# A change to a kernel

A Trainium2 kernel in Tile. Each change is traced through the code before it is run; then its result is given, and at the end why.

## The inputs

From the reference program:

~~~python
D_MODEL = 2048
BATCH = 1
SEQ = 512
DEPTH = 1
D_A = D_MODEL // 2
HEAD_SIZE = 64
N_HEADS_A = D_A // HEAD_SIZE
LORA_W = 64
LORA_A = 64
D_B = D_MODEL // 2
CONV_GROUPS = 16
CONV_WIDTH = 3
N_BRANCH = 2
RMS_EPS = 1e-6
GN_EPS = 64e-5
COLS_A = 3 * D_A + LORA_W + LORA_A
OFF_ZA = COLS_A
OFF_B = OFF_ZA + D_A
OFF_GATE = OFF_B + 4 * D_B
N_IN = OFF_GATE + N_BRANCH * D_MODEL
kernel_name = "hybrid_rwkv7_shortconv_gated_merge"
_drawn_inputs = setup_inputs
def setup_inputs(seed: int = 0) -> dict:
    key = jax.random.key(seed)
    ks = jax.random.split(key, 24)
    L, D = DEPTH, D_MODEL
    nrm = lambda k, s, sc: jax.random.normal(k, s, jnp.float32) * sc
    return {
        "x": nrm(ks[0], (BATCH, SEQ, D), 1.0),
        "c": nrm(ks[1], (BATCH, D), 1.0),
        "ada_w": nrm(ks[2], (L, D, 3 * D), 0.5 * D ** -0.5),
        "ada_b": nrm(ks[3], (L, 3 * D), 0.01),
        "pre_gain": 1.0 + nrm(ks[4], (L, D), 0.05),
        "post_gain": 1.0 + nrm(ks[5], (L, D), 0.05),
        "w_in": nrm(ks[6], (L, D, N_IN), D ** -0.5),
        "mu_shift": jax.random.uniform(ks[7], (L, COLS_A), jnp.float32),
        "w0": nrm(ks[8], (L, D_A), 1.0),
        "w2": nrm(ks[9], (L, LORA_W, D_A), 0.5 * LORA_W ** -0.5),
        "a0": nrm(ks[10], (L, D_A), 0.5),
        "a2": nrm(ks[11], (L, LORA_A, D_A), 0.5 * LORA_A ** -0.5),
        "k_k": 0.85 + nrm(ks[12], (L, D_A), 0.05),
        "k_a": 1.0 + nrm(ks[13], (L, D_A), 0.05),
        "r_k": nrm(ks[14], (L, N_HEADS_A, HEAD_SIZE), 0.1),
        "lnx_gain": 1.0 + nrm(ks[15], (L, D_A), 0.05),
        "lnx_bias": nrm(ks[16], (L, D_A), 0.01),
        "conv_w": nrm(ks[17], (L, CONV_WIDTH, D_B), CONV_WIDTH ** -0.5),
        "p_a": nrm(ks[18], (L, D_A, D), D_A ** -0.5),
        "p_b": nrm(ks[19], (L, D_B, D), D_B ** -0.5),
        "w_out": nrm(ks[20], (L, D, D), D ** -0.5),
    }
def setup_inputs(seed=0):
    import zlib
    import numpy as np
    out = dict(_drawn_inputs(seed))
    spreads = {}
    factors = {'ada_b': 4.421,
     'post_gain': 3.69,
     'w2': 3.985,
     'k_k': 36.959,
     'k_a': 4.656,
     'lnx_gain': 6.495,
     'lnx_bias': 51.062}
    for name, (base, spread) in spreads.items():
        noise = np.random.default_rng([zlib.crc32(name.encode()), seed]).standard_normal(out[name].shape)
        drawn = base * np.exp(spread * noise) if base else spread * noise
        out[name] = __import__('jax').numpy.asarray(drawn.astype(out[name].dtype))
    for name, factor in factors.items():
        out[name] = (out[name] * factor).astype(out[name].dtype)
    return out
~~~

## The kernel

This version passes the check below. Parts that the changes do not touch are left out, as marked.

~~~python
import math
from contextlib import ExitStack
import concourse.bass as bass
import concourse.tile as tile
from concourse import mybir
from concourse._compat import with_exitstack
F32 = mybir.dt.float32
F32R = mybir.dt.float32r
I32 = mybir.dt.int32
AF = mybir.ActivationFunctionType
ALU = mybir.AluOpType
PSUM = bass.MemoryType.PSUM
DRAM = bass.MemoryType.DRAM
P = 128
T = 512
D = 2048
KT = D // P
DA = 1024
NP = DA // P
NH = 2
HS = 64
C = 64
NC = T // C
HB = C // 2
RMS_EPS = 1e-6
GN_EPS = 64e-5
NQ = D // T
DECAY = math.exp(-0.5)
MAGIC = 0x5F3759DF
WAIT = dict(w=9.41, a=1.49, k=5.88, kk=8.64, g0=9.5, g=2.2, inv=80.0, p=2.0, y=2.0, t=1.3, z=1.3, u=2.0,
            s=4.4, n=25.0, b=12.0)
STEP = 0.66
URGENT = 3000
T_R, T_K, T_V, T_LORA, T_ZA, T_BG, T_CG, T_HB, T_ZB, T_GA, T_GB = 0, 8, 16, 24, 25, 33, 41, 49, 57, 65, 81
NT_IN = 97
PRM = {}
# ... lines 37 to 41 left out
NPRM = _n
NY = 3
NYC = 10
NM = 42
NGB, NGA = 16, 12
BANKS = dict(mm=2, pg=2, pc=2, py=1, sm=1)
NR = 4
NTMP = 7
RAW = 4
GROUPS = ((0, 1), (1, 1), (2, 2), (4, 4), (8, 4), (12, 4))
NX = 3
NXY = 0
FIRST = (T_R, T_K, T_V, T_LORA) + tuple(t + i for i in range(NX) for t in (T_CG, T_HB, T_BG, T_ZB))
ND = 8
NPE = 1
LOOK = 3
NADA = 12
AHEAD = 2
KPOOL = 4
KREST = 8
PMOD = 2
PSH = 1
ACOL = 20.0
ASTEP = 7.5
AACC = 5.5
JLATE = 8
ALATE = 10.0
AMOD = 4.0
@with_exitstack
def trunk(ctx: ExitStack, tc: tile.TileContext, xT_d, x_d, prm_d, ada1_d, ada2_d, rows_d, w_d, lora_d, pa_d, pb_d,
          wo_d, out_d):
    nc = tc.nc
    V, A, G, TE, S = nc.vector, nc.scalar, nc.gpsimd, nc.tensor, nc.sync
    cst = ctx.enter_context(tc.tile_pool(name="cst", bufs=1))
    hp = ctx.enter_context(tc.tile_pool(name="hp", bufs=1))
    wp = ctx.enter_context(tc.tile_pool(name="wp", bufs=1))
    ev = ctx.enter_context(tc.tile_pool(name="ev", bufs=1))
    yp = ctx.enter_context(tc.tile_pool(name="yp", bufs=NY))
    dp = ctx.enter_context(tc.tile_pool(name="dp", bufs=2, space=DRAM))
    psp = ctx.enter_context(tc.tile_pool(name="psp", bufs=1, space=PSUM))
    def bank(tag, name, n=T):
        return psp.tile([P, T], F32, tag=tag, bufs=BANKS[tag], name=name)[:, 0:n]
    def yslot(name, dt=F32, pool=yp):
        return pool.tile([P, T], dt, tag="ys", name=name)
    prm = cst.tile([P, NPRM], F32, name="prm")
    A.dma_start(prm, prm_d)
    def pc(name, i, n=1):
        o = PRM[name] + i
        return prm[:, o:o + n]
    ident = cst.tile([P, P], F32, name="ident")
    G.memset(ident, 1.0)
    G.affine_select(ident, ident, [[-1, P]], ALU.is_equal, 0.0, base=0, channel_multiplier=1)
    ones = cst.tile([P, C], F32, name="ones")
    G.memset(ones, 1.0)
    hsum = ev.tile([P, T], F32, tag="cv", bufs=1, name="hsum")[:, 0:P]
# ... lines 97 to 99 left out
    hsumr = cst.tile([P, P], F32R, name="hsumr")
    V.tensor_copy(hsumr, hsum)
    gmask = cst.tile([P, P], F32, name="gmask")
    G.memset(gmask, 1.0)
    for r0 in (0, C):
# ... lines 105 to 107 left out
    twoid = cst.tile([P, C], F32, name="twoid")
    V.tensor_copy(twoid[0:C, :], ident[0:C, 0:C])
    V.tensor_copy(twoid[C:P, :], ident[C:P, C:P])
    omu = cst.tile([P, 25], F32, name="omu")
    V.tensor_scalar(omu, pc("mu", 0, 25), -1.0, 1.0, ALU.mult, ALU.add)
    hw0 = cst.tile([P, 16], F32, name="hw0")
    V.tensor_scalar(hw0, pc("w0", 0, 16), 0.5, None, ALU.mult)
    oka = cst.tile([P, 8], F32, name="oka")
    V.tensor_scalar(oka, pc("ka", 0, 8), -1.0, 1.0, ALU.mult, ALU.add)
    def hslot(name, dt=F32R):
        return hp.tile([P, T], dt, tag="h", bufs=2 * KT, name=name)
    hH, hL = [None] * KT, [None] * KT
    def rsqrt(y, s, u, it=3):
        V.tensor_scalar(y.bitcast(I32), s.bitcast(I32), 1, None, ALU.logical_shift_right)
        V.tensor_scalar(y.bitcast(I32), y.bitcast(I32), -1, MAGIC, ALU.mult, ALU.add)
        for _ in range(it):
            V.tensor_tensor(u, y, y, ALU.mult)
            V.scalar_tensor_tensor(u, u, -0.5, s, ALU.mult, ALU.mult)
            V.scalar_tensor_tensor(y, u, 1.5, y, ALU.add, ALU.mult)
    def split(H, L, src, eng=G):
        A.activation(H, src, AF.Copy)
        eng.tensor_tensor(L, src, H.bitcast(F32), ALU.subtract)
    def quarter(src, name):
        raw = wp.tile([P, 4, P], F32, tag="raw", bufs=RAW, name=f"raw_{name}")
        S.dma_start(raw, src)
        H = wp.tile([P, 4, P], F32R, tag="wH", bufs=4, name=f"wH_{name}")
        L = wp.tile([P, 4, P], F32R, tag="wL", bufs=4, name=f"wL_{name}")
        split(H, L, raw)
        return H, L
    def three(ps, wH, wL, xH, xL, start, stop):
        TE.matmul(ps, wH, xH, start=start, stop=False)
        TE.matmul(ps, wH, xL, start=False, stop=False)
        TE.matmul(ps, wL, xH, start=False, stop=stop)
    def product(ps, src, rH, rL, name):
        n = len(rH)
        for q in range(n // 4):
            H, L = quarter(src(q), f"{name}_{q}")
            for i in range(4):
                k = 4 * q + i
                three(ps, H[:, i, :], L[:, i, :], rH[k], rL[k], k == 0, k == n - 1)
# ... lines 148 to 169 left out
    def evac_z(ps, name):
        th = ev.tile([P, T], F32, tag="th", bufs=1, name=f"th_{name}")
        A.activation(th, ps, AF.Tanh, scale=0.5)
        o = yslot(name)
        V.scalar_tensor_tensor(o, th, 1.0, ps, ALU.add, ALU.mult)
        return o
    cs = cst.tile([P, KT], F32, name="cs")
# ... lines 177 to 181 left out
    gp = mixers.enter_context(tc.tile_pool(name="gp", bufs=1 + NX))
    for i in range(1 + NX):
        g4 = gp.tile([P, 4, T], F32, tag="Gm", name=f"firsts{i}")
        first.update({t: g4[:, k, :] for k, t in enumerate(FIRST[4 * i:4 * i + 4])})
    yb_s = dp.tile([NP, P, T], F32, tag="yb", bufs=1, name="yb_s")
    hold = {}
    def use_cg(i, ps):
        cg = ev.tile([P, T], F32, tag="cv", bufs=1, name=f"cg{i}")
        A.activation(cg, ps, AF.Copy)
        hold["cg", i] = cg
    def use_hb(i, ps):
        u = ev.tile([P, T], F32, tag="u", bufs=1, name=f"u{i}")
        V.tensor_tensor(u, ps, hold.pop(("cg", i)), ALU.mult)
        v = ev.tile([P, T], F32, tag="cv", bufs=1, name=f"cv{i}")
        A.activation(v, u, AF.Copy, scale=pc("cw", 16 + i))
        V.scalar_tensor_tensor(v[:, 1:T], u[:, 0:T - 1], pc("cw", 8 + i), v[:, 1:T], ALU.mult, ALU.add)
        V.scalar_tensor_tensor(v[:, 2:T], u[:, 0:T - 2], pc("cw", i), v[:, 2:T], ALU.mult, ALU.add)
        hold["cv", i] = v
    def use_bg(i, ps):
        V.tensor_tensor(hold["cv", i], ps, hold["cv", i], ALU.mult)
    def use_zb(i, ps):
        yb = evac_z(ps, f"yb{i}")
        V.scalar_tensor_tensor(yb, hold.pop(("cv", i)), 0.5, yb, ALU.mult, ALU.mult)
        S.dma_start(yb_s[i], yb)
    USES = ((T_CG, use_cg), (T_HB, use_hb), (T_BG, use_bg), (T_ZB, use_zb))
    with tc.tile_pool(name="ap", bufs=1) as ap:
# ... lines 208 to 210 left out
        cpad = ap.tile([P, KT, 32], F32, name="cpad")
        G.memset(cpad, 0.0)
        V.tensor_copy(cpad[:, :, 0:1], cs.unsqueeze(2))
        ab1 = ap.tile([P, KT], F32, name="ab1")
        V.tensor_scalar(ab1, pc("ab", KT, KT), 1.0, None, ALU.add)
        ada, accs, ready, found = {}, {}, set(), []
        def part(j, kk):
            return ada[j][kk // 4][:, kk % 4, :], cs[:, kk:kk + 1]
        def fetch(j):
            ada[j] = [ap.tile([P, 4, 2 * P], F32, tag="ada", bufs=NADA, name=f"ada{j}_{i}") for i in range(4)]
            for i in (2, 3, 0, 1):
                S.dma_start(ada[j][i], ada1_d[j][:, 4 * i:4 * i + 4, :])
        def columns(j):
            nd = ND if j >= NPE else 0
            p4 = bank("sm", f"p4_{j}", 2 * P)
            order = list(range(8, KT)) + list(range(nd, 8))
            for i, kk in enumerate(order):
                if i == 8:
                    yield
                g = 32 * (i % 4)
                TE.matmul(p4[g:g + 32, :], cpad[:, kk, :], part(j, kk)[0], start=(i < 4), stop=(i >= len(order) - 4),
                          tile_position=(0, g))
            acc = [ap.tile([P, 2 * P], F32, tag=f"acc{i}", bufs=3, name=f"acc{j}_{i}") for i in range(2 if nd else 1)]
            accs[j] = acc[0]
            if nd:
                for kk in range(nd):
                    t = acc[(kk + 1) % 2]
                    if kk < 2:
                        V.tensor_scalar(t, *part(j, kk), None, ALU.mult)
                    else:
                        V.scalar_tensor_tensor(t, *part(j, kk), t, ALU.mult, ALU.add)
                V.tensor_tensor(acc[0], acc[0], acc[1], ALU.add)
                V.tensor_tensor(acc[0], acc[0], p4, ALU.add)
            else:
                V.tensor_copy(acc[0], p4)
        def modulate(j):
            pm = bank("py", f"pm{j}", 2)
            for i in range(2):
                TE.matmul(pm[:, i:i + 1], accs[j][:, i * P:(i + 1) * P], ones[:, 0:1], start=True, stop=True)
            md = ap.tile([P, 2], F32, tag="md", bufs=2, name=f"md{j}")
            V.tensor_scalar(md[:, 1:2], pm[:, 1:2], ab1[:, j:j + 1], pc("pre", j), ALU.add, ALU.mult)
            V.tensor_tensor(md[:, 0:1], pm[:, 0:1], pc("ab", j), ALU.add)
            xs = ap.tile([P, T], F32, tag="t", bufs=3, name=f"xs{j}")
            V.scalar_tensor_tensor(xs, xT[j], md[:, 1:2], found[0], ALU.mult, ALU.mult)
            hH[j], hL[j] = hslot(f"hH{j}"), hslot(f"hL{j}")
            A.activation(hH[j], xs, AF.Identity, bias=md[:, 0:1])
            V.scalar_tensor_tensor(hL[j], xs, md[:, 0:1], hH[j].bitcast(F32), ALU.add, ALU.subtract)
        blocks = [(k0, n, FIRST[t0:t0 + 4 // n]) for k0, n in GROUPS for t0 in range(0, len(FIRST), 4 // n)
                  if k0 < KREST or t0 < 4]
        loaded = []
        def load():
            if len(loaded) == len(blocks):
                return
            k0, n, ts = blocks[len(loaded)]
            nm = f"{k0}_{ts[0]}"
            raw = wp.tile([P, 4, P], F32, tag="raw", bufs=RAW, name=f"fraw{nm}")
            ts = sorted(ts)
            step = ts[1] - ts[0] if n < 4 else 1
            (S if len(loaded) < AHEAD else A).dma_start(
                raw.rearrange("p (i k) c -> p i k c", k=n),
                w_d[ts[0]:ts[-1] + 1:step, k0 // 4, :, k0 % 4:k0 % 4 + n, :].rearrange("i p k c -> p i k c"))
            H = wp.tile([P, 4, P], F32R, tag="wH", bufs=4, name=f"fH{nm}")
            L = wp.tile([P, 4, P], F32R, tag="wL", bufs=4, name=f"fL{nm}")
            split(H, L, raw)
            loaded.append((H, L, {t: n * i for i, t in enumerate(ts)}))
        fetch(0)
        for _ in range(AHEAD):
# ... lines 278 to 280 left out
        def rms():
            pss = bank("py", "pss")
            for k in range(KT):
                sq = ap.tile([P, T], F32, tag="t", bufs=3, name=f"sq{k}")
# ... lines 285 to 287 left out
            sums = ap.tile([P, T], F32, tag="t", bufs=3, name="sums")
            A.activation(sums, pss, AF.Copy)
            yield
            pst = bank("pc", "pst", 4)
            for i in range(4):
                TE.matmul(pst[:, i:i + 1], sums[:, i * P:(i + 1) * P], ones[:, 0:1], start=True, stop=True)
            yield
            with tc.high_priority():
                ms = ap.tile([P, 3, 4], F32, name="ms")
                V.tensor_scalar(ms[:, 0], pst, 1.0 / (32 * D), RMS_EPS, ALU.mult, ALU.add)
                rsqrt(ms[:, 1], ms[:, 0], ms[:, 2])
                rsb = ap.tile([P, 4, P], F32, tag="t", bufs=3, name="rsb")
                V.tensor_copy(rsb, ms[:, 1].unsqueeze(2).to_broadcast([P, 4, P]))
                psr = bank("py", "psr").rearrange("p (a b) -> p a b", a=4)
                for i in range(4):
                    TE.matmul(psr[:, i, :], rsb[:, i, :], ident, start=True, stop=True)
                rstd = ap.tile([P, T], F32, name="rstd")
                V.tensor_copy(rstd, psr.rearrange("p a b -> p (a b)"))
                found.append(rstd)
        def firsts():
            for b, (k0, n, ts) in enumerate(blocks):
                H, L, at = loaded[b]
                load()
                for t in ts:
                    ps = bank(("mm", "pg", "pc")[FIRST.index(t) % 3], f"fps{k0}_{t}")
                    for k in range(n):
                        while k0 + k not in ready:
                            yield True
                        three(ps, H[:, at[t] + k, :], L[:, at[t] + k, :], hH[k0 + k], hL[k0 + k], k == 0, k == n - 1)
                        yield
                    if 0 < k0 <= KPOOL and FIRST.index(t) % PMOD < PSH:
                        s = ap.tile([P, T], F32, tag="s", bufs=2, name=f"fs{k0}_{t}")
                        A.activation(s, ps, AF.Copy)
                        G.tensor_tensor(first[t], first[t], s, ALU.add)
                    elif k0:
                        V.tensor_tensor(first[t], ps, first[t], ALU.add)
                    else:
                        A.activation(first[t], ps, AF.Copy)
        start = {}
        for j in range(KT):
            start["c", j] = ACOL + ASTEP * j - (2.0 if j < NPE else 0)
            start["m", j] = start["c", j] + (AACC if j < JLATE else ALATE)
            start["h", j] = start["m", j] + AMOD
        todo = sorted(start, key=lambda e: start[e])
        todo.remove(("c", 0))
        now, stream = start[todo[0]], firsts()
        with tc.manual_schedule(engines={mybir.EngineType.PE}):
            with tc.high_priority(offset=URGENT // 2):
                c0, r0 = columns(0), rms()
                for g in (r0, r0, c0, c0, r0):
                    next(g, None)
            fetch(LOOK)
            while stream or todo:
                while todo and (start[todo[0]] <= now or not stream):
                    what, j = todo.pop(0)
                    if what == "c":
                        with tc.high_priority(offset=URGENT // 2):
                            list(columns(j))
                        if j + LOOK < KT:
                            fetch(j + LOOK)
                        now += 1.25
                    elif what == "m":
                        with tc.high_priority(offset=URGENT):
                            modulate(j)
                        now += 0.3
                    else:
                        ready.add(j)
                if stream:
                    try:
                        if next(stream):
                            now = max(now, start[todo[0]])
                        else:
                            now += STEP
                    except StopIteration:
                        stream = None
    early = [("b", j, T_GB + j) for j in range(NGB)] + [("a", j, T_GA + j) for j in range(NGA)]
    gate_s = {e[:2]: k for k, e in enumerate(early)}
    th_s = dp.tile([len(early), P, T], F32, tag="th", bufs=1, name="th_s")
    ya_s = dp.tile([NP, P, T], F32, tag="ya", bufs=1, name="ya_s")
    with tc.tile_pool(name="rp", bufs=1) as rp:
        def tmp(name, dt=F32):
            return rp.tile([P, T], dt, tag="t", bufs=NTMP, name=name)
        def c3(t):
            return t.rearrange("p (c t) -> p c t", c=NC)
        def within(ps, w, H, L):
            TE.matmul(ps, w, H, start=True, stop=False)
            TE.matmul(ps, w, L, start=False, stop=True)
        def lerp(dst, ps, i):
            m = ev.tile([P, T], F32, tag="th", bufs=1, name=f"lm{i}")
            A.activation(m, ps, AF.Copy, scale=pc("mu", i))
            V.scalar_tensor_tensor(dst[:, 1:T], ps[:, 1:T], omu[:, i:i + 1], m[:, 0:T - 1], ALU.mult, ALU.add)
            V.tensor_scalar(dst[:, 0:1], ps[:, 0:1], omu[:, i:i + 1], None, ALU.mult)
        keep = rp.tile([P, NC // 2, C], F32, name="keep")
        G.memset(keep, 1.0)
        G.memset(keep[:, :, 0:1], 0.0)
        la = tmp("la")
        lerp(la, first[T_LORA], T_LORA)
        A.activation(la[0:HS, :], la[0:HS, :], AF.Tanh)
        twin = tmp("twin")
        S.dma_start(twin[HS:P, :], la[0:HS, :])
        S.dma_start(twin[0:HS, :], la[HS:P, :])
        laH = [rp.tile([P, T], F32R, name=f"laH{i}") for i in range(2)]
        laL = rp.tile([P, T], F32R, name="laL")
        wz = rp.tile([P, 2, P], F32R, name="wz")
        halves = (slice(0, HS), slice(HS, P))
        for i, b in enumerate(halves):
            A.activation(laH[i][b, :], la[b, :], AF.Copy)
            G.tensor_tensor(laL[b, :], la[b, :], laH[i][b, :].bitcast(F32), ALU.subtract)
            A.activation(wz[halves[1 - i], i], ident[halves[1 - i], :], AF.Copy, scale=0.0)
            A.activation(laH[i][halves[1 - i], :], twin[halves[1 - i], :], AF.Copy)
        def lowrank(ps, w, i):
            TE.matmul(ps, w, laH[i], start=True, stop=False)
            TE.matmul(ps, wz[:, i], laL, start=False, stop=True)
        def small(name):
            return bank("sm", f"ps_{name}")
        def prepare(j, got, out):
            n = f"_{j}"
            wa = rp.tile([P, 2, P], F32R, tag="wa", name="wa" + n)
            raw = tmp("raw" + n).rearrange("p (a b c) -> p a b c", a=2, b=2)
            S.dma_start(raw[:, 0], lora_d[j])
            for i, b in enumerate(halves):
                o = halves[1 - i]
                A.activation(wa[b, i], raw[b, 0, i], AF.Copy)
                A.activation(wz[b, i], raw[b, 0, i], AF.Copy)
                A.activation(raw[o, 1, i].bitcast(F32R), raw[o, 0, i], AF.Copy)
                G.tensor_tensor(wa[o, i], raw[o, 0, i], raw[o, 1, i], ALU.subtract)
            yield 0, WAIT["w"]
            psw = small("w" + n)
            lowrank(psw, wa[:, 0], 0)
            lw = tmp("lw" + n)
            A.activation(lw, psw, AF.Tanh, bias=hw0[:, j:j + 1], scale=0.5)
            V.tensor_scalar(lw, lw, -0.5 * DECAY, -0.5 * DECAY, ALU.mult, ALU.add)
            cum3 = c3(lw)
# ... lines 421 to 423 left out
            dec = rp.tile([P, NC, C + 1], F32, tag="dec", name="dec" + n)
            G.memset(dec[:, :, 0:1], 1.0)
            A.activation(dec[:, :, 1:C + 1], cum3, AF.Exp)
            A.activation(lw, lw, AF.Exp, scale=-1.0)
            end = rp.tile([P, NC], F32, tag="end", bufs=2, name="end" + n)
            A.activation(end.unsqueeze(2), dec[:, :, C:C + 1], AF.Copy)
            yield 0.5, WAIT["a"]
            psa = small("a" + n)
            lowrank(psa, wa[:, 1], 1)
            a = tmp("a" + n)
            A.activation(a, psa, AF.Tanh, bias=hw0[:, 8 + j:9 + j], scale=0.5)
            V.tensor_scalar(a, a, 0.5, 0.5, ALU.mult, ALU.add)
            while "k" not in got:
                yield 0, 0
            kr = got["k"]
            sq = tmp("sq" + n)
            A.activation(sq, kr, AF.Square, scale=pc("kk", j))
            sH, sL = tmp("sH" + n, F32R), tmp("sL" + n, F32R)
            split(sH, sL, sq)
            yield 0.5, WAIT["k"]
            psk = small("k" + n)
            within(psk, hsumr, sH, sL)
            V.tensor_scalar(sq, psk, 1e-24, None, ALU.max)
            kk = tmp("kk" + n)
            rsqrt(kk, sq, tmp("ku" + n))
            V.scalar_tensor_tensor(kk, kr, pc("kk", j), kk, ALU.mult, ALU.mult)
            u = tmp("u" + n)
            G.tensor_scalar(u, a, pc("ka", j), oka[:, j:j + 1], ALU.mult, ALU.add)
            V.tensor_tensor(kr, kr, u, ALU.mult)
            yield 0.5, WAIT["kk"]
            while "r" not in got or at["chain"] < j - 1:
                yield 0, 0
            rr, vv = got["r"], got["v"]
            AR = rp.tile([P, NC, P], F32, tag="AR", bufs=2, name="AR" + n)
            BK = blocks_of(j)
            V.tensor_tensor(a, kk, a, ALU.mult)
            for h, b in enumerate(halves):
                o = halves[1 - h]
                V.scalar_tensor_tensor(AR[b, :, b], c3(kk)[b], -1.0, dec[b, :, 0:C], ALU.mult, ALU.mult)
                V.tensor_tensor(BK[b, :, 0, b], c3(a)[b], cum3[b], ALU.mult)
                V.tensor_tensor(AR[b, :, o], c3(rr)[b], dec[b, :, 1:C + 1], ALU.mult)
                V.tensor_tensor(BK[b, :, 1, b], c3(kr)[b], cum3[b], ALU.mult)
            V.scalar_tensor_tensor(kr, rr, pc("rk", j), kr, ALU.mult, ALU.mult)
            bHL = tmp("bH" + n, F32R), tmp("bL" + n, F32R)
            split(*bHL, kr)
            out.update(AR=AR, end=end, vpad=got["vpad"])
            at["ops"] = j + 1
# ... lines 471 to 473 left out
            bon = rp.tile([P, T], F32, tag="bon", bufs=2, name="bon" + n)
# ... lines 475 to 477 left out
        BKs = [rp.tile([P, NC, 2, P], F32, name="BK0"), gp.tile([P, NC, 2, P], F32, tag="Gm", name="BK1")]
        GG = rp.tile([P, 2, NC, P], F32, name="GG0")
        XB = rp.tile([P, NC, P], F32, name="XB")
        SB = rp.tile([P, 2, P], F32, name="SB")
        UB = rp.tile([P, P], F32, name="UB")
# ... lines 483 to 485 left out
        def room_of(name, zero=False):
            if name not in rooms:
                rooms[name] = gp.tile([P, 2, NC, P], F32, tag="Gm", name=name)
                if zero:
                    G.memset(rooms[name], 0.0)
            return rooms[name][:, 0], rooms[name][:, 1]
        def blocks_of(j):
            if j == 1:
                G.memset(BKs[1], 0.0)
            return BKs[j % 2]
        def invert(j, AR, out, **_):
            n = f"_{j}"
            yield 0, WAIT["g0"]
            GB, GK = room_of("GG") if j % 2 else (GG[:, 0], GG[:, 1])
            BK = BKs[j % 2]
            for c0 in (0, 4):
                for i, g in enumerate((GB, GK)):
                    pg = four("pg", f"pg{n}_{c0}_{i}")
                    for k in range(4):
# ... lines 505 to 507 left out
            NB = NH * NC * 2
            s1 = dp.tile([NH * NC, 2, HB, HB], F32, tag="s1", name="s1" + n)
# ... lines 510 to 513 left out
            M = rp.tile([P, NC * P], F32, tag="M", name="M" + n)
            wide = lambda r: M[r:r + NB].rearrange("p (a b) -> p a b", a=HB)
            part = lambda i, h: M[blk[h][1], i * NC * HB:(i + 1) * NC * HB].rearrange("p (c t) -> p c t", c=NC)
            X, XT = wide(0), wide(C)
            S.dma_start(X, s1.rearrange("q b s t -> (q b) s t"))
            G.memset(M[0:NB, 0:NC * P:HB + 1], 1.0)
            for s in range(HB - 1):
                m = HB - 1 - s
                w = rp.tile([P, 16 * 16], F32, tag="invt", name=f"invt{n}_{s}")
# ... lines 523 to 527 left out
            s2 = dp.tile([NH * NC, 2, HB, HB], F32, tag="s2", name="s2" + n)
            S.dma_start(s2.rearrange("q b t j -> (q b) t j"), X)
            V.tensor_copy(XT, X.rearrange("p t j -> p j t"))
            s3 = dp.tile([NH * NC, 2, HB, HB], F32, tag="s3", name="s3" + n)
# ... lines 532 to 537 left out
            def lower(name, left, right):
                ps = [bank("pg", f"{name}{h}{n}", NC * HB).rearrange("p (c t) -> p c t", c=NC) for h in range(NH)]
                for c in range(NC):
                    for h in range(NH):
                        l, r = left(h, c), right(h, c)
                        row = h * C + (HB if name == "py" else 0)
                        TE.matmul(ps[h][blk[h][1], c, :], l, r, start=True, stop=True,
                                  tile_position=(row, h * C + HB))
                return ps
# ... lines 547 to 555 left out
        def four(tag, name):
            return bank(tag, name).rearrange("p (a b) -> p a b", a=4)
        def chunks(j, AR, GB, GK, bon, end, vpad, za, **_):
            n = f"_{j}"
            VB, YB = room_of("VY", True)
            Z, Kt = room_of("ZK")
            BK = BKs[j % 2]
# ... lines 563 to 593 left out
            for c in range(NC):
# ... lines 595 to 601 left out
                for b in halves:
                    A.activation(UB[b, b], o1[b, b], AF.Copy)
                if 0 < c < NC - 1:
                    A.activation(S1, S0, AF.Copy, scale=end[:, c:c + 1])
                yield 0.45, WAIT["u"]
                if c < NC - 1:
                    TE.matmul(o2, Kt[:, c, :], VB[:, c, :], start=True, stop=False)
                TE.matmul(o2, Z[:, c, :], UB, start=(c == NC - 1), stop=True)
                if c < NC - 1:
                    for b in halves:
                        e = end[b, c:c + 1]
                        if c:
                            V.scalar_tensor_tensor(S1[b, b], o2[b, b], e, S1[b, b], ALU.mult, ALU.add)
                        else:
                            V.tensor_scalar(S1[b, b], o2[b, b], e, None, ALU.mult)
                if c % 4 == 3:
                    for h in range(NH):
                        b, o = halves[h], halves[1 - h]
                        A.activation(yt[o, c - 3:c + 1, :], p1[o, :, b], AF.Copy)
                        V.tensor_tensor(yt[o, c - 3:c + 1, :], p2[o, :, b], yt[o, c - 3:c + 1, :], ALU.add)
                yield 0.45, WAIT["s"]
            at["chain"] = j + 1
            st = rp.tile([P, 4, NC], F32, tag="st", name="st" + n)
            m, s, rs, ru = (st[:, i, :] for i in range(4))
            V.tensor_reduce(m, yt, mybir.AxisListType.X, ALU.add)
            V.tensor_scalar(m, m, 1.0 / HS, None, ALU.mult)
            V.tensor_tensor(yt, yt, m.unsqueeze(2).to_broadcast([P, NC, C]), ALU.subtract)
            sq = tmp("ysq" + n).rearrange("p (c v) -> p c v", c=NC)
            A.activation(sq, yt, AF.Square)
# ... lines 631 to 633 left out
            for h in range(NH):
                b, o = halves[h], halves[1 - h]
                V.tensor_tensor(YB[o, :, b], yt[o], rs[o].unsqueeze(2).to_broadcast([C, NC, C]), ALU.mult)
            yield 0.0, WAIT["n"]
            yps = bank("pc", "y" + n)
            for c in range(NC):
                TE.matmul(yps[:, c * C:(c + 1) * C], YB[:, c, :], twoid, start=True, stop=True)
            y = tmp("y" + n)
            A.activation(y, yps, AF.Identity, bias=pc("lb", j), scale=pc("lg", j))
            G.tensor_tensor(y, y, bon, ALU.add)
            yield 1.8, 0.0
# ... lines 645 to 650 left out
        def col(t, name, use, k0=0):
            ps = bank("mm", f"ps_{name}")
            for q in range(k0 // 4, KT // 4):
                H, L = quarter(w_d[t, q], f"{name}_{q}")
                for i in range(4):
                    k = 4 * q + i
                    three(ps, H[:, i, :], L[:, i, :], hH[k], hL[k], k == k0, k == KT - 1)
                    if k < KT - 1:
                        yield
            with tc.high_priority(offset=URGENT // 2):
                use(ps)
            yield
        za, rkv, ops = {}, [dict() for _ in range(NP)], [dict() for _ in range(NP)]
        def use_rkv(j, t, ps):
            if t // NP == 2:
                pad = rp.tile([P, T + 2 * C], F32, tag="v", bufs=2, name=f"v{t}")
                d = pad[:, C:C + T]
            else:
                d = rp.tile([P, T], F32, tag="rk", bufs=2, name=f"rk{t}")
            lerp(d, ps, t)
            if t // NP == 2:
                G.memset(pad[:, 0:C], 0.0)
                G.memset(pad[:, C + T:], 0.0)
                rkv[j]["vpad"] = pad
            rkv[j]["rkv"[t // NP]] = d
        def use_conv(i, t, f, ps):
            if i < NX:
                V.tensor_tensor(first[t], ps, first[t], ALU.add)
                ps = first[t]
            f(i, ps)
            if NXY <= i < NX and f is use_zb:
                at["extra"] += 1
        def use_za(j, ps):
            za[j] = evac_z(ps, f"za{j}")
        def use_gate(k, ps):
            th = yslot(f"th{k}")
            A.activation(th, ps, AF.Tanh, scale=0.5)
            S.dma_start(th_s[k], th)
        for t in (T_K, T_V, T_R):
            use_rkv(0, t, first[t])
        triples = [(j, t) for j in range(1, NP) for t in (T_K, T_V, T_R)]
        convs = [(t + i, f, i) for i in list(range(NXY, NX)) + list(range(NXY)) + list(range(NX, NP)) for t, f in USES]
        gates = list(range(NP))
        waiting = list(early)
        turned, begun = set(), {0}
        at = {"ops": 0, "inv": 0, "chunks": 0, "extra": 0, "turned": 0, "chain": 0}
        def room(j):
            return at["ops"] >= j and (j < NR - 2 or j - (NR - 2) in turned)
        def main():
            while triples or convs or gates or waiting:
                if triples and at["extra"] == NX - NXY and (triples[0][1] != T_K or room(triples[0][0])):
                    j, t = triples.pop(0)
                    begun.add(j)
                    yield from col(t + j, f"c{t + j}", lambda ps: use_rkv(j, t + j, ps))
                elif gates and gates[0] <= at["chunks"] + (0 if convs else 1):
                    j = gates.pop(0)
                    yield from col(T_ZA + j, f"c{T_ZA + j}", lambda ps: use_za(j, ps))
                elif convs:
                    t, f, i = convs.pop(0)
                    yield from col(t, f"c{t}", lambda ps: use_conv(i, t, f, ps), KREST if i < NX else 0)
                elif waiting:
                    b, j, t = waiting.pop(0)
                    yield from col(t, f"c{t}", lambda ps: use_gate(gate_s[b, j], ps))
                else:
                    yield True
        def side(name, behind, make):
            for j in range(NP):
                while not behind(j):
                    yield 0, 0
                yield from make(j)
                at[name] = j + 1
        drive(main(), [
            [side("chunks", lambda j: at["inv"] > j and "bon" in ops[j], lambda j: chunks(j, za=za, **ops[j])),
             0.0, URGENT],
            [side("inv", lambda j: at["ops"] > j,
                  lambda j: invert(j, out=ops[j], **ops[j])), 0.0, 0],
            [side("ops", lambda j: j in begun, lambda j: prepare(j, rkv[j], ops[j])), 0.0, 0]])
    mixers.close()
    with tc.tile_pool(name="mp", bufs=1) as mp, tc.tile_pool(name="yc", bufs=NYC) as yc:
        def mslot(name, dt=F32):
            return mp.tile([P, T], dt, tag="ms", bufs=NM, name=name)
        def gated(j, tg, p_d, yH, yL, name):
            if (name, j) in gate_s:
                th = ev.tile([P, T], F32, tag=("th", "cv")[j % 2], bufs=1, name=f"th_{name}{j}")
                S.dma_start(th, th_s[gate_s[name, j]])
            else:
                ps1 = bank("mm", f"pg_{name}{j}")
                product(ps1, lambda q: w_d[tg + j, q], hH, hL, f"g{name}{j}")
                th = ev.tile([P, T], F32, tag="th", bufs=1, name=f"th_{name}{j}")
                A.activation(th, ps1, AF.Tanh, scale=0.5)
            ps2 = bank("pg", f"py_{name}{j}")
            product(ps2, lambda q: p_d[j, q], yH, yL, f"p{name}{j}")
            return th, ps2
        bHL = [(mslot(f"bH{i}", F32R), mslot(f"bL{i}", F32R)) for i in range(NP)]
        for i in range(NP):
            yb = yslot(f"yb{i}", pool=yc)
            S.dma_start(yb, yb_s[i])
            split(*bHL[i], yb, V)
        bH, bL = zip(*bHL)
        gg = [mslot(f"gg{n}") for n in range(NQ)]
        onesr = mp.tile([P, P], F32R, name="onesr")
        for i in range(2):
            V.tensor_copy(onesr[:, i * C:(i + 1) * C], ones)
        def gate_part(n, kk, slot):
            sl = slice(n * T, (n + 1) * T)
            row = slot(f"gr{n}_{kk}")
            S.dma_start(row, ada2_d[kk, :, sl])
            if kk:
                V.scalar_tensor_tensor(gg[n], row, cs[:, kk:kk + 1], gg[n], ALU.mult, ALU.add)
            else:
                V.tensor_scalar(gg[n], row, cs[:, 0:1], None, ALU.mult)
        def gate_row(n, slot):
            sl = slice(n * T, (n + 1) * T)
            pg = bank("pg", f"pgate{n}")
            gH, gL = slot(f"gH{n}", F32R), slot(f"gL{n}", F32R)
            split(gH, gL, gg[n], V)
            TE.matmul(pg, onesr, gH, start=True, stop=False)
            TE.matmul(pg, onesr, gL, start=False, stop=True)
            for i, op in ((0, ALU.add), (1, ALU.mult)):
                row = slot(f"row{n}_{i}")
                S.dma_start(row, rows_d[i:i + 1, sl].to_broadcast([P, T]))
                V.tensor_tensor(gg[n], gg[n] if i else pg, row, op)
        def gate_parts(n, slot):
            for _ in range(n):
                if parts:
                    e = parts.pop(0)
                    gate_part(e // KT, e % KT, slot)
                    if e % KT == KT - 1:
                        gate_row(e // KT, slot)
        parts = list(range(NQ * KT))
        mr = [None] * KT
        for j in range(KT):
            th, ps2 = gated(j, T_GB, pb_d, bH, bL, "b")
            mr[j] = mslot(f"m{j}")
            V.scalar_tensor_tensor(mr[j], th, 1.0, ps2, ALU.add, ALU.mult)
            gate_parts(3, lambda name, dt=F32: yslot(name, dt, yc))
        aH, aL = [], []
        for i in range(NP):
            if i < NP - 1:
                ya = ev.tile([P, T], F32, tag=("cv", "u")[i % 2], bufs=1, name=f"ya{i}")
                S.dma_start(ya, ya_s[i])
            else:
                ya = za[i]
            H = yslot(f"aH{i}", F32R, yc)
            L = yslot(f"aL{i}", F32R) if i < NY - 1 else mslot(f"aL{i}", F32R)
            split(H, L, ya, V)
            aH.append(H)
            aL.append(L)
        mH, mL = [], []
        for j in range(KT):
            th, ps2 = gated(j, T_GA, pa_d, aH, aL, "a")
            V.scalar_tensor_tensor(th, th, 1.0, ps2, ALU.add, ALU.mult)
            m = ev.tile([P, T], F32, tag="u", bufs=1, name=f"mm{j}")
            G.tensor_tensor(m, th, mr[j], ALU.add)
            H, L = mslot(f"mH{j}", F32R), mslot(f"mL{j}", F32R)
            A.activation(H, m, AF.Copy, scale=0.5)
            V.scalar_tensor_tensor(L, m, 0.5, H.bitcast(F32), ALU.mult, ALU.subtract)
            mH.append(H)
            mL.append(L)
            gate_parts(4, mslot)
        o = [[None] * NQ for _ in range(4)]
        ssq = cst.tile([P, 4, NQ], F32, name="ssq")
        def wo(n, k, last):
            raw = mslot(f"wo{n}_{k}") if last else wp.tile([P, T], F32, tag="raw", bufs=RAW, name=f"wo{n}_{k}")
            S.dma_start(raw, wo_d[k, :, n * T:(n + 1) * T])
            if last:
                H, L = hslot(f"oH{k}"), hslot(f"oL{k}")
            else:
                H = wp.tile([P, T], F32R, tag="wH", bufs=4, name=f"oH{n}_{k}")
                L = wp.tile([P, T], F32R, tag="wL", bufs=4, name=f"oL{n}_{k}")
            split(H, L, raw, V if last else G)
            return H, L
        def osum(i, n, ps):
            sq = ev.tile([P, T], F32, tag="th", bufs=1, name=f"osq{i}_{n}")
            A.activation(sq, ps, AF.Square, accum_out=ssq[:, i, n:n + 1])
        def omm(ps, i, k, W):
            m0 = slice(i * P, (i + 1) * P)
            three(ps, mH[k][:, m0], mL[k][:, m0], W[0], W[1], k == 0, k == KT - 1)
        for n in range(NQ - 1):
            tags = ("pc", "pc", "py", "sm") if n % 2 == 0 else ("mm", "mm", "pg", "pg")
            pso = [bank(tags[i], f"po{n}_{i}") for i in range(4)]
            for k in range(KT):
                W = wo(n, k, False)
                for i in range(4):
                    omm(pso[i], i, k, W)
            for i in range(4):
                o[i][n] = yslot(f"o{i}_{n}", pool=yc if n < 2 else yp)
                osum(i, n, pso[i])
                V.tensor_tensor(o[i][n], pso[i], gg[n], ALU.mult)
        Ws = [wo(NQ - 1, k, True) for k in range(KT)]
        for i in range(4):
            rs = cst.tile([P, 4], F32, tag="rs", bufs=2, name=f"ors{i}")
            V.tensor_reduce(rs[:, 0:1], ssq[:, i, 0:NQ - 1], mybir.AxisListType.X, ALU.add)
            V.tensor_scalar(rs[:, 0:1], rs[:, 0:1], D * RMS_EPS, None, ALU.add)
            xr = [mslot(f"xr{i}_{n}") for n in range(NQ)]
            for n in range(NQ):
                S.dma_start(xr[n], x_d[i * P:(i + 1) * P, n * T:(n + 1) * T])
            ps = bank(("mm", "pg")[i % 2], f"pl{i}")
            for k in range(KT):
                omm(ps, i, k, Ws[k])
            osum(i, NQ - 1, ps)
            og = ev.tile([P, T], F32, tag=("u", "cv")[i % 2], bufs=1, name=f"ol{i}")
            A.activation(og, ps, AF.Copy)
            G.tensor_tensor(og, og, gg[NQ - 1], ALU.mult)
            V.tensor_scalar(rs[:, 1:2], ssq[:, i, NQ - 1:NQ], rs[:, 0:1], 1.0 / D, ALU.add, ALU.mult)
            rsqrt(rs[:, 2:3], rs[:, 1:2], rs[:, 3:4])
            A.activation(o[i][0], o[i][0], AF.Copy, scale=rs[:, 2:3])
            G.tensor_tensor(xr[0], o[i][0], xr[0], ALU.add)
            o[i][NQ - 1] = og
            for n in (1, 2, 3, 0):
                if n:
                    V.scalar_tensor_tensor(xr[n], o[i][n], rs[:, 2:3], xr[n], ALU.mult, ALU.add)
                S.dma_start(out_d[i * P:(i + 1) * P, n * T:(n + 1) * T], xr[n])
_INS = ["xT", "x", "prm", "ada1", "ada2", "rows", "w", "lora", "pa", "pb", "wo"]
def _lay(x, c, ada_w, ada_b, pre_gain, post_gain, w_in, mu_shift, w0, w2, a0, a2, k_k, k_a, r_k, lnx_gain, lnx_bias,
         conv_w, p_a, p_b, w_out):
    import numpy as np
    def cols(v):
        return np.asarray(v).reshape(-1, P).T
    def quarters(w):
        w = np.asarray(w)
        k, n = w.shape
        return w.reshape(k // T, 4, P, n // P, P).transpose(3, 0, 2, 1, 4)
    ada = np.asarray(ada_w)[0]
    ab = np.asarray(ada_b)[0]
    return {
# ... lines 877 to 881 left out
        "ada2": ada[:, 2 * D:].reshape(KT, P, D),
        "rows": np.stack([ab[2 * D:], np.asarray(post_gain)[0]]),
        "w": quarters(np.asarray(w_in)[0]),
        "lora": np.stack([np.tile(np.asarray(v)[0], (2, 1)).reshape(P, NP, P) for v in (w2, a2)], axis=2).transpose(
# ... lines 886 to 890 left out
def kernel(**inputs):
# ... lines 892 to 899 left out
    for name in _INS:
        a = _np.ascontiguousarray(laid[name])
        arrays[f"in_{name}_dram"] = a
        args.append(nc.dram_tensor(f"in_{name}_dram", a.shape, _mybir.dt.from_np(a.dtype), kind="ExternalInput").ap())
    args.append(nc.dram_tensor("out_0_dram", (T, D), _mybir.dt.float32, kind="ExternalOutput").ap())
    with _tile.TileContext(nc) as tc:
        trunk(tc, *args)
    r = _run(nc, [arrays], core_ids=[0])
    return r.results[0]["out_0_dram"].reshape(1, T, D)
~~~

## The check

Each version is built for the chip and then run in the instruction-level simulator with its race detector on. The run must end, and the outputs must be finite and agree with the reference within bounds. A version can fail by a data race, a semaphore race, a deadlock, NaN or inf, wrong values, a read of memory that it has not written, or a refusal by the build. The simulator fills memory that was never written with NaN and refuses most reads of bytes that still belong to an earlier tile. Tile gives a tile its slot at its first write; tiles of one tag take their slots in the order in which the code first writes them, while other ready work may be reordered; a deadlock over slots is found when the kernel is built. The race detector takes semaphore waits and drains, with what follows from them, as order. Queue order serves between TensorE's matmuls and transposes, except in the row-tile case below; on another engine it does not order a compute instruction's write after an earlier compute instruction's read, whatever the distance. It also counts as data races, when nothing orders them, two engines on one PSUM bank and 32-partition quadrant, reads included; two matmuls from different row tiles of one tiling mode into one bank and quadrant; and two Pool instructions in which different Q7 cores both read or both write the same 16 partitions, the cores being counted from each operand's start partition. A wait on an engine's compute instruction covers its earlier compute instructions. Most reads of SBUF or PSUM bytes last written under another tensor's name are refused, padding included.

## Change 1, to the kernel above

~~~diff
--- before.py
+++ after.py
@@ -360,7 +360,7 @@
                             now += STEP
                     except StopIteration:
                         stream = None
-    early = [("b", j, T_GB + j) for j in range(NGB)] + [("a", j, T_GA + j) for j in range(NGA)]
+    early = [("b", j, T_GB + j) for j in range(NGB)] + [("a", j, T_GA + j) for j in range(KT - NGA, KT)]
     gate_s = {e[:2]: k for k, e in enumerate(early)}
     th_s = dp.tile([len(early), P, T], F32, tag="th", bufs=1, name="th_s")
     ya_s = dp.tile([NP, P, T], F32, tag="ya", bufs=1, name="ya_s")
@@ -729,18 +729,24 @@
     with tc.tile_pool(name="mp", bufs=1) as mp, tc.tile_pool(name="yc", bufs=NYC) as yc:
         def mslot(name, dt=F32):
             return mp.tile([P, T], dt, tag="ms", bufs=NM, name=name)
+        def tanh_gate(j, tg, name, slot):
+            ps1 = bank("mm", f"pg_{name}{j}")
+            product(ps1, lambda q: w_d[tg + j, q], hH, hL, f"g{name}{j}")
+            th = slot(f"th_{name}{j}")
+            A.activation(th, ps1, AF.Tanh, scale=0.5)
+            return th
         def gated(j, tg, p_d, yH, yL, name):
-            if (name, j) in gate_s:
+            if (name, j) in held:
+                th = held.pop((name, j))
+            elif (name, j) in gate_s:
                 th = ev.tile([P, T], F32, tag=("th", "cv")[j % 2], bufs=1, name=f"th_{name}{j}")
                 S.dma_start(th, th_s[gate_s[name, j]])
             else:
-                ps1 = bank("mm", f"pg_{name}{j}")
-                product(ps1, lambda q: w_d[tg + j, q], hH, hL, f"g{name}{j}")
-                th = ev.tile([P, T], F32, tag="th", bufs=1, name=f"th_{name}{j}")
-                A.activation(th, ps1, AF.Tanh, scale=0.5)
+                th = tanh_gate(j, tg, name, lambda nm: ev.tile([P, T], F32, tag="th", bufs=1, name=nm))
             ps2 = bank("pg", f"py_{name}{j}")
             product(ps2, lambda q: p_d[j, q], yH, yL, f"p{name}{j}")
             return th, ps2
+        held = {("a", 0): tanh_gate(0, T_GA, "a", yslot)}
         bHL = [(mslot(f"bH{i}", F32R), mslot(f"bL{i}", F32R)) for i in range(NP)]
         for i in range(NP):
             yb = yslot(f"yb{i}", pool=yc)
@@ -751,39 +757,45 @@
         onesr = mp.tile([P, P], F32R, name="onesr")
         for i in range(2):
             V.tensor_copy(onesr[:, i * C:(i + 1) * C], ones)
-        def gate_part(n, kk, slot):
-            sl = slice(n * T, (n + 1) * T)
-            row = slot(f"gr{n}_{kk}")
-            S.dma_start(row, ada2_d[kk, :, sl])
+        rows, gates = {}, {}
+        def gate_load(e):
+            rows[e] = mslot(f"gr{e}")
+            S.dma_start(rows[e], ada2_d[e % KT, :, e // KT * T:(e // KT + 1) * T])
+        def gate_add(e):
+            n, kk = e // KT, e % KT
             if kk:
-                V.scalar_tensor_tensor(gg[n], row, cs[:, kk:kk + 1], gg[n], ALU.mult, ALU.add)
+                V.scalar_tensor_tensor(gg[n], rows.pop(e), cs[:, kk:kk + 1], gg[n], ALU.mult, ALU.add)
             else:
-                V.tensor_scalar(gg[n], row, cs[:, 0:1], None, ALU.mult)
-        def gate_row(n, slot):
-            sl = slice(n * T, (n + 1) * T)
-            pg = bank("pg", f"pgate{n}")
-            gH, gL = slot(f"gH{n}", F32R), slot(f"gL{n}", F32R)
-            split(gH, gL, gg[n], V)
+                V.tensor_scalar(gg[n], rows.pop(e), cs[:, 0:1], None, ALU.mult)
+        def gate_split(n):
+            gates[n] = mslot(f"gH{n}", F32R), mslot(f"gL{n}", F32R), mslot(f"row{n}_0"), mslot(f"row{n}_1")
+            for i in range(2):
+                S.dma_start(gates[n][2 + i], rows_d[i:i + 1, n * T:(n + 1) * T].to_broadcast([P, T]))
+            split(gates[n][0], gates[n][1], gg[n], V)
+        def gate_row(n):
+            pg = bank("sm" if n < NQ - 1 else "mm", f"pgate{n}")
+            gH, gL, r0, r1 = gates.pop(n)
             TE.matmul(pg, onesr, gH, start=True, stop=False)
             TE.matmul(pg, onesr, gL, start=False, stop=True)
-            for i, op in ((0, ALU.add), (1, ALU.mult)):
-                row = slot(f"row{n}_{i}")
-                S.dma_start(row, rows_d[i:i + 1, sl].to_broadcast([P, T]))
-                V.tensor_tensor(gg[n], gg[n] if i else pg, row, op)
-        def gate_parts(n, slot):
-            for _ in range(n):
-                if parts:
-                    e = parts.pop(0)
-                    gate_part(e // KT, e % KT, slot)
-                    if e % KT == KT - 1:
-                        gate_row(e // KT, slot)
-        parts = list(range(NQ * KT))
+            V.tensor_tensor(gg[n], pg, r0, ALU.add)
+            V.tensor_tensor(gg[n], gg[n], r1, ALU.mult)
+        def gate_step(i):
+            for e in (2 * i - 2, 2 * i - 1):
+                if 0 <= e < NQ * KT:
+                    gate_add(e)
+            for e in (2 * i, 2 * i + 1):
+                if e < NQ * KT:
+                    gate_load(e)
+            if i % 8 == 2 and i > 8:
+                gate_split(i // 8 - 1)
+            if i % 8 == 4 and i > 8:
+                gate_row(i // 8 - 1)
         mr = [None] * KT
         for j in range(KT):
             th, ps2 = gated(j, T_GB, pb_d, bH, bL, "b")
             mr[j] = mslot(f"m{j}")
             V.scalar_tensor_tensor(mr[j], th, 1.0, ps2, ALU.add, ALU.mult)
-            gate_parts(3, lambda name, dt=F32: yslot(name, dt, yc))
+            gate_step(j)
         aH, aL = [], []
         for i in range(NP):
             if i < NP - 1:
@@ -796,8 +808,8 @@
             split(H, L, ya, V)
             aH.append(H)
             aL.append(L)
-        mH, mL = [], []
-        for j in range(KT):
+        mH, mL = [None] * KT, [None] * KT
+        for i, j in enumerate((1, 0) + tuple(range(2, KT))):
             th, ps2 = gated(j, T_GA, pa_d, aH, aL, "a")
             V.scalar_tensor_tensor(th, th, 1.0, ps2, ALU.add, ALU.mult)
             m = ev.tile([P, T], F32, tag="u", bufs=1, name=f"mm{j}")
@@ -805,9 +817,8 @@
             H, L = mslot(f"mH{j}", F32R), mslot(f"mL{j}", F32R)
             A.activation(H, m, AF.Copy, scale=0.5)
             V.scalar_tensor_tensor(L, m, 0.5, H.bitcast(F32), ALU.mult, ALU.subtract)
-            mH.append(H)
-            mL.append(L)
-            gate_parts(4, mslot)
+            mH[j], mL[j] = H, L
+            gate_step(KT + i)
         o = [[None] * NQ for _ in range(4)]
         ssq = cst.tile([P, 4, NQ], F32, name="ssq")
         def wo(n, k, last):
@@ -833,6 +844,8 @@
                 W = wo(n, k, False)
                 for i in range(4):
                     omm(pso[i], i, k, W)
+                if n == 0 and k < 5:
+                    gate_step(2 * KT + k)
             for i in range(4):
                 o[i][n] = yslot(f"o{i}_{n}", pool=yc if n < 2 else yp)
                 osum(i, n, pso[i])
@@ -850,8 +863,7 @@
                 omm(ps, i, k, Ws[k])
             osum(i, NQ - 1, ps)
             og = ev.tile([P, T], F32, tag=("u", "cv")[i % 2], bufs=1, name=f"ol{i}")
-            A.activation(og, ps, AF.Copy)
-            G.tensor_tensor(og, og, gg[NQ - 1], ALU.mult)
+            V.tensor_tensor(og, ps, gg[NQ - 1], ALU.mult)
             V.tensor_scalar(rs[:, 1:2], ssq[:, i, NQ - 1:NQ], rs[:, 0:1], 1.0 / D, ALU.add, ALU.mult)
             rsqrt(rs[:, 2:3], rs[:, 1:2], rs[:, 3:4])
             A.activation(o[i][0], o[i][0], AF.Copy, scale=rs[:, 2:3])
~~~

### Trace

1. The hunks, in the diff's order.
 - `early`: the "a" gates kept in DRAM become j = 4..15 (KT - NGA = 4); `th_s` still holds 28 entries.
 - `tanh_gate` is new and `gated` first looks in `held`; bank tag "mm".
 - `held = {("a", 0): tanh_gate(0, T_GA, "a", yslot)}`: one more tile of tag "ys" in pool `yp` (NY = 3).
 - The gate row work becomes `gate_load`, `gate_add`, `gate_split`, `gate_row`, `gate_step`: the "b" loop's rows move from `yc` to tag "ms" (NM = 42), and `pgate` moves from "pg" to "sm" or "mm".
 - The "b" loop calls `gate_step(j)`.
 - The "a" loop runs in the order 1, 0, 2..15, with `mH`, `mL` indexed and `gate_step(KT + i)`.
 - The first output pass calls `gate_step(32..36)`.
 - `og` is now a VectorE multiply straight from PSUM.
 Lines of `chunks`, `prepare`, `drive`, `rms`, `invert`, `kernel` and `_lay` are left out.

2. `early` and `gate_s`. Keys become ("a", 4)..("a", 15) at k = 16..27, and `main` pops (b, j, t) with t = T_GA + j. The writer `use_gate(gate_s[b, j], ps)` and the reader `th_s[gate_s[name, j]]` use the same key. j = 1..3 take the else branch and j = 0 comes from `held`. Each of the 16 gates has exactly one source.

3. Names. `rows, gates = {}, {}` rebinds `gates`, which the closure `main` reads as a list. `main` loops `while triples or convs or gates or waiting`, and the rebinding stands after `drive(...)` and `mixers.close()`. How `drive` exhausts the generator is left out, but the later code needs all of its results, so the generator has ended. `held` is assigned before `gated` is first called.

4. `gate_step` arithmetic. i = 0 loads rows 0 and 1. i = 1 adds 0 and 1, then loads 2 and 3. i = 8 adds 14 and 15, so gg[0] is complete. i = 10 splits gate 0 and i = 12 runs its row. The splits fall at 10, 18, 26, 34 and the rows at 12, 20, 28, 36. gg[3] receives row 63 at i = 32, before its split at 34. The last call is `gate_step(36)`, so all four gates are finished. Every `rows.pop(e)` follows its `gate_load(e)` by one step. The values are as before.

5. Is "ms" too small? In the "b" loop at i = 12: bH/bL 16, gg 2, mr 13, gates 4, rows about 4, giving 39 of 42. At its end: 16 + 2 + 16 + 2 = 36, before the bH/bL slots come back. In the "a" loop: aL 6, gg up to 4, mr falling by one per trip and mH/mL rising by two. At trip i = 12 (before the new pair) that is 6 + 4 + 4 + 24 = 38, with 2 to 4 rows. At the last trips the rows come close to the limit: after trip 14, 6 + 4 + 1 + 30 = 41, with two rows in flight. That makes 43 at a moment when the next pair is still to come, so a tight spot exists. At that point aL is still needed for the last product. The rows of trip 14 (e = 60, 61) come after mH/mL of trip 14 in tag order; the first may take slot 42, and the second has to wait for a release. gate_add(60) at the next step frees a slot, but the next pair mH[15], mL[15] and row 61 need more: mr[15] is freed by `m`, which does not need row 61, so row 61 can take that slot. Then the adds of 60 and 61 free two slots for the pair, giving 6 + 4 + 32 = 42. Rows 62 and 63 wait until aL is released after the last product, which needs only mr-free operands. No cycle follows from "ms" alone; the adds are not behind a later slot.

6. Now "ys" in `yp`, three slots. Who is live when the aL tiles are written?
 - `evac_z` allocates `o = yslot(name)`, whose default pool is `yp`, so za[7] has a `yp` slot. It is read at i = 7 by `ya = za[i]` and `split(H, L, ya, V)`. Lines 645 to 650 of `chunks` are left out, but za[7] is the dictionary entry that `use_za` made, and the printed read is of that entry.
 - th_a0 is written by `A.activation(th, ps1, AF.Tanh, scale=0.5)` into `yslot`, before any aL. It is read only in the "a" loop at j = 0, by `V.scalar_tensor_tensor(th, th, 1.0, ps2, ...)` and then by `G.tensor_tensor(m, th, mr[j], ALU.add)`.
 - `L = yslot(f"aL{i}", F32R) if i < NY - 1` makes aL0 and aL1, both read by every "a" product through j = 15.
 The demand is za[7], th_a0, aL0, aL1: four tiles in three slots. Without th_a0 the count was exactly three. The yb and aH tiles use `pool=yc`, a different pool, and do not help.

7. Can a slot come back before aL1 needs it? aL0 lives until the last "a" product. th_a0 is released only after `ps2` of j = 0, whose product contracts over all of aH and aL, aL1 included (`three(..., rH[k], rL[k], ...)` for k = 0..7). So th_a0 waits for aL1. The remaining hope is za[7].

8. Could the i = 7 split be reordered ahead of aL1, freeing za[7]? Its outputs are aH7 (pool `yc`) and aL7 (tag "ms"), tags different from aL1's. The source tiles decide it: `ya = ev.tile([P, T], F32, tag=("cv", "u")[i % 2], bufs=1, ...)`. ya1 sits in "u" with one buffer and is read by `eng.tensor_tensor(L, src, ...)` for aL1. While aL1 has no slot, that subtraction does not run and ya1 keeps "u". ya3 is the next tile of "u", so its DMA cannot start, and aH3 and aL3 have no source. aH7 is a later tile of the tag that holds aH3, and first writes of one tag keep code order; the same holds for aL7 after aL3 in "ms". So aH7 and aL7 wait for aH3 and aL3, and za[7] is not released.

9. The cycle is closed: aL1 waits for za[7]'s slot; za[7] waits for aL7; aL7 waits for aL3 and aH7, which waits for aH3; both of these wait for ya3; ya3 waits for ya1's buffer; ya1 waits for aL1. The other exit, th_a0, waits for aL1 through the j = 0 product. The new loop order 1, 0 does not alter it, since j = 1 needs aL1 as well. No choice of ready work breaks this.

10. The remaining places. `pgate` for n < 3 in "sm" and n = 3 in "mm": pass n = 0 of the output uses pc, pc, py, sm, so "mm" is free for gate 3 at k = 4. The `og` multiply has one PSUM input and one SBUF input, which the Trainium skill's PSUM page allows for VectorE. `osum` on ScalarE and the multiply on VectorE read the same bank, and Tile's semaphores serialise two engines on one bank. mH and mL are filled by index before `omm` reads them.

11. Weighing. The only fault found is the slot cycle in `yp`, and it follows on every schedule. Values, banks and "ms" hold up. The forecast is that the build will find the deadlock over slots, before any simulation.

Verdict before the run: it deadlocks (chance of passing: 5 in 100).

### Result

The version deadlocked.

~~~text
DeadlockException: Deadlock detected!
Tile ya3_12609 (needed by I-12610, InstDMACopy from kernel.py::803) is waiting for a slot of tag 'u' of pool 'ev' (bufs=1); all of that tag's slots are held by ya1_12597.
Tile aL1_12600 (needed by I-12602, InstTensorTensor from kernel.py::129) is waiting for a slot of tag 'ys' of pool 'yp' (bufs=3); all of that tag's slots are held by aL0_12594, th_a0_11771, za7_9866.
Tile ya6_12627 (needed by I-12628, InstDMACopy from kernel.py::803) is waiting for a slot of tag 'cv' of pool 'ev' (bufs=1); all of that tag's slots are held by ya4_12615.
Tile wH_ga2_0_12815 (needed by I-12817, InstActivation from kernel.py::128) is waiting for a slot of tag 'wH' of pool 'wp' (bufs=4); all of that tag's slots are held by wH_pa0_0_12765, wH_pa0_1_12783, wH_pa1_0_12715, wH_pa1_1_12733.
Tile raw_pa2_0_12888 (needed by I-12889, InstDMACopy from kernel.py::132) is waiting for a slot of tag 'raw' of pool 'wp' (bufs=4); all of that tag's slots are held by raw_ga2_0_12813, raw_ga2_1_12831, raw_ga2_2_12849, raw_ga2_3_12867.
If the tiles on a line above must be live at the same time, raise bufs= for their tag or give some of them another tag.
  line 917, in kernel: with _tile.TileContext(nc) as tc:
~~~

## Trying a fix

Steps 6 to 9 hold: the message's second line names the four tiles they count, aL1 waiting behind aL0, th_a0 and za7 with bufs=3. The ya3 line shows ya1 holding "u". The repair must keep th_a0 outside `yp`; "ms" receives it before the reads need aL1.

~~~diff
--- before.py
+++ after.py
@@ -747,5 +747,5 @@
             product(ps2, lambda q: p_d[j, q], yH, yL, f"p{name}{j}")
             return th, ps2
-        held = {("a", 0): tanh_gate(0, T_GA, "a", yslot)}
+        held = {("a", 0): tanh_gate(0, T_GA, "a", mslot)}
         bHL = [(mslot(f"bH{i}", F32R), mslot(f"bL{i}", F32R)) for i in range(NP)]
         for i in range(NP):
~~~

`yp` then holds only za7, aL0 and aL1. In "ms", th_a0 raises the first loop's peak to about 40 of 42 and leaves at trip 1. Later, trip 12 reaches 6 + 3 + 26 + 4 + 4 = 43 unless `gate_row(2)` frees its four tiles first; it depends on no later slot. Trip 14 reaches 41, so rows 60 and 61 pass singly. That tightness, hidden until now, is the main risk. Chance of passing: 82 in 100.

The patched version passed the check.

The run confirms that the build now orders every tile and that the outputs agree; it does not show how close "ms" came to 42, nor was the patched version run on a chip. The patch cures the fault. The early product for gate 0 stays, but its tanh now likely waits for bytes of `mp` that earlier pools used. No other printed place needs mending. Moving th_a0 out of `yp` was one repair and not a must: the message also offers more slots for the tag, though the printed pools already take about 208 KiB a partition, so a fourth one would need room given up by other pools. The tightness at trip 14 was not hidden either, since step 5 had counted it; only that at trip 12 was new.

## Why change 1 failed

The rule is the check's own: tiles of one tag are first written in code order, so a later tile cannot overtake one that waits for a slot. Before the change, tag "ys" of `yp` held exactly its NY = 3 tiles when the `aL` tiles were made, and none of them needed a fourth slot to be released.

On a chip. The build stops while the instructions are being ordered, so no program exists and nothing reaches a chip.

The trace in hindsight. The forecast was right, and steps 6 to 9 decided it.

Step 5 has two false counts. The first is "6 + 4 + 4 + 24 = 38" at trip i = 12. It leaves out the four tiles of `gates[2]`, made at `gate_step(26)` and used at `gate_step(28)`, which follows that trip's pair. The sum is 42 before any rows, and 44 with rows 54 and 55, unless `gate_row(2)` runs ahead. The second is "6 + 4 + 32 = 42" for the last pair: mH[15] and mL[15] are written from `m`, which comes after the last "a" product, so the six aL tiles have no reader left by then and need not be counted. Neither touches the finding; the patched version keeps these tiles in "ms" and builds, which settles the doubt about that tag.

Step 3 leaned on the left-out `drive`, and step 6 on left-out lines of `chunks`; the message confirms that za7 still held its slot.

To carry over. When a change adds a tile to a tag and the live tiles may then outnumber its slots, list the tiles live when the tag's next tile is first written, and follow each holder's last reader to see whether it needs that next tile, including through other tags' first-write order.
